# A change to a kernel

A Trainium2 kernel in Tile. Each change is traced through the code before it is run; then its result is given, and at the end why.

## The inputs

From the reference program:

~~~python
D_MODEL = 1024
BATCH = 1
SEQ = 512
DEPTH = 1
CONV_A_WIDTH = 512
CONV_A_K = 3
DN_HEADS = 8
DN_DK = 128
DN_DV = 128
DN_CONV_K = 5
CHUNK = 64
DN_QK = DN_HEADS * DN_DK
DN_VW = DN_HEADS * DN_DV
N_BRANCH = 2
D_FF = 2816
N_MOD = 9
EPS = 1e-6
SPLIT_SIZES = (
    CONV_A_WIDTH,
    CONV_A_WIDTH,
    CONV_A_WIDTH,
    2 * DN_QK + DN_VW,
    DN_VW,
    4 * DN_HEADS,
    N_BRANCH * D_MODEL,
)
IN_COLS = sum(SPLIT_SIZES)
SPLIT_OFFSETS = tuple(int(v) for v in np.cumsum(SPLIT_SIZES)[:-1])
kernel_name = "bidir_hybrid_conv_gdn_macaron_adaln"
_drawn_inputs = setup_inputs
def setup_inputs(seed: int = 0) -> dict:
    key = jax.random.key(seed)
    ks = jax.random.split(key, 24)
    L = DEPTH
    f32 = jnp.float32
    def nrm(k, shape, fan_in):
        return jax.random.normal(k, shape, f32) * (fan_in ** -0.5)
    def gain(k, shape):
        return 1.0 + 0.02 * jax.random.normal(k, shape, f32)
    def a_log(k):
        return jnp.log(jax.random.uniform(k, (L, DN_HEADS), f32, minval=1.0, maxval=16.0))
    def dt_bias(k):
        dt = jnp.exp(jax.random.uniform(k, (L, DN_HEADS), f32,
                                        minval=math.log(1e-3), maxval=math.log(1e-1)))
        return dt + jnp.log(-jnp.expm1(-dt))
    return {
        "x": jax.random.normal(ks[0], (BATCH, SEQ, D_MODEL), f32),
        "c": jax.random.normal(ks[1], (BATCH, D_MODEL), f32),
        "w_ada": nrm(ks[2], (L, D_MODEL, N_MOD * D_MODEL), D_MODEL),
        "b_ada": 0.02 * jax.random.normal(ks[3], (L, N_MOD * D_MODEL), f32),
        "norm_ffn1": gain(ks[4], (L, D_MODEL)),
        "w_ffn1_up": nrm(ks[5], (L, D_MODEL, 2 * D_FF), D_MODEL),
        "w_ffn1_down": nrm(ks[6], (L, D_FF, D_MODEL), D_FF),
        "norm_mix": gain(ks[7], (L, D_MODEL)),
        "w_in": nrm(ks[8], (L, D_MODEL, IN_COLS), D_MODEL),
        "conv_a": nrm(ks[9], (L, CONV_A_K, CONV_A_WIDTH), CONV_A_K),
        "conv_dn": nrm(ks[10], (L, DN_CONV_K, 2 * DN_QK + DN_VW), DN_CONV_K),
        "a_log_fwd": a_log(ks[11]),
        "dt_bias_fwd": dt_bias(ks[12]),
        "a_log_bwd": a_log(ks[13]),
        "dt_bias_bwd": dt_bias(ks[14]),
        "dn_norm": gain(ks[15], (L, DN_DV)),
        "w_a_out": nrm(ks[16], (L, CONV_A_WIDTH, D_MODEL), CONV_A_WIDTH),
        "w_b_out": nrm(ks[17], (L, DN_VW, D_MODEL), DN_VW),
        "w_out": nrm(ks[18], (L, D_MODEL, D_MODEL), D_MODEL),
        "norm_ffn2": gain(ks[19], (L, D_MODEL)),
        "w_ffn2_up": nrm(ks[20], (L, D_MODEL, 2 * D_FF), D_MODEL),
        "w_ffn2_down": nrm(ks[21], (L, D_FF, D_MODEL), D_FF),
        "norm_final": gain(ks[22], (D_MODEL,)),
    }
def setup_inputs(seed=0):
    import zlib
    import numpy as np
    out = dict(_drawn_inputs(seed))
    spreads = {}
    factors = {'norm_ffn1': 5.49,
     'norm_mix': 2.816,
     'a_log_bwd': 2.843,
     'dn_norm': 45.808,
     'norm_ffn2': 22.89,
     'norm_final': 7.839}
    for name, (base, spread) in spreads.items():
        noise = np.random.default_rng([zlib.crc32(name.encode()), seed]).standard_normal(out[name].shape)
        drawn = base * np.exp(spread * noise) if base else spread * noise
        out[name] = __import__('jax').numpy.asarray(drawn.astype(out[name].dtype))
    for name, factor in factors.items():
        out[name] = (out[name] * factor).astype(out[name].dtype)
    return out
~~~

## The kernel

This version passes the check below.

~~~python
from contextlib import ExitStack
import concourse.bass as bass
import concourse.tile as tile
from concourse import mybir
from concourse._compat import with_exitstack
F32 = mybir.dt.float32
F32R = mybir.dt.float32r
I32 = mybir.dt.int32
ACT = mybir.ActivationFunctionType
ALU = mybir.AluOpType
AX = mybir.AxisListType
PSUM = bass.MemoryType.PSUM
DRAM = bass.MemoryType.DRAM
P = 128
T = 512
D = 1024
KT = D // P
FF = 2816
FT = FF // P
NC = T // P
H = 8
EPS = 1e-6
WOFF = 1000
@with_exitstack
def tile_layer(
    ctx: ExitStack,
    tc: tile.TileContext,
    xT,
    cT,
    w_ada,
    b_ada,
    norms,
    dnn,
    w1u,
    w1d,
    w_in,
    w_ba,
    cva,
    cvd,
    hp,
    w_ao,
    w_bo,
    w_o,
    w2u,
    w2d,
    out,
):
    nc = tc.nc
    pe, act, dve, pool = nc.tensor, nc.scalar, nc.vector, nc.gpsimd
    def open_pool(stack, name, bufs=1, **kw):
        return stack.enter_context(tc.tile_pool(name=name, bufs=bufs, **kw))
    const = open_pool(ctx, "const")
    wraw = open_pool(ctx, "wraw", bufs=4)
    wsp = open_pool(ctx, "wsp", bufs=2)
    upool = open_pool(ctx, "upool")
    big = open_pool(ctx, "big")
    sm = {}
    psum = open_pool(ctx, "psum", bufs=3, space=PSUM)
    psx = open_pool(ctx, "psx", bufs=1, space=PSUM)
    psum_ch = open_pool(ctx, "psum_ch", bufs=3, space=PSUM)
    def bank(tag="acc", pool_=None):
        return (pool_ or psum).tile([P, 512], F32, tag=tag, name=tag)
    ones = const.tile([P, P], F32, name="ones")
    pool.memset(ones[:], 1.0)
    ident = const.tile([P, P], F32, name="ident")
    pool.affine_select(out=ident[:], in_=ones[:], pattern=[[-1, P]], compare_op=ALU.is_equal,
                       fill=0.0, base=0, channel_multiplier=1)
    tri = const.tile([P, 2, P], F32, name="tri")
    pool.affine_select(out=tri[:, 0, :], in_=ones[:], pattern=[[1, P]], compare_op=ALU.is_ge,
                       fill=0.0, base=0, channel_multiplier=-1)
    pool.affine_select(out=tri[:, 1, :], in_=ones[:], pattern=[[-1, P]], compare_op=ALU.is_ge,
                       fill=0.0, base=0, channel_multiplier=1)
    mhalf = const.tile([P, 32], F32, name="mhalf")
    pool.memset(mhalf[:], -0.5)
    c_sb = const.tile([P, KT], F32, name="c_sb")
    nc.sync.dma_start(c_sb[:], cT)
    b_sb = const.tile([P, 72], F32, name="b_sb")
    nc.scalar.dma_start(b_sb[:], b_ada)
    nw = const.tile([P, 4, KT], F32, name="nw")
    nc.scalar.dma_start(nw[:], norms)
    dn_w = const.tile([P, 1], F32, name="dn_w")
    nc.scalar.dma_start(dn_w[:], dnn)
    cva_sb = const.tile([P, 4, 3], F32, name="cva_sb")
    nc.scalar.dma_start(cva_sb[:], cva)
    cvd_sb = const.tile([P, 24, 5], F32, name="cvd_sb")
    nc.scalar.dma_start(cvd_sb[:], cvd)
    hp_sb = const.tile([P, 2, 16], F32, name="hp_sb")
    nc.scalar.dma_start(hp_sb[:], hp.unsqueeze(0).to_broadcast([P, 2, 16]))
    h = big.tile([P, KT, T], F32, tag="big", name="h")
    nc.sync.dma_start(h[:, 0:4, :], xT[:, 0:4, :])
    nc.scalar.dma_start(h[:, 4:8, :], xT[:, 4:8, :])
    cs = const.tile([P, KT], F32, name="cs")
    act.activation(out=cs[:], in_=c_sb[:], func=ACT.Silu)
    mod = const.tile([P, 72], F32, name="mod")
    ga = const.tile([P, 3, KT], F32, name="ga")
    def ada_block(n):
        acc = sm["p"].tile([P, 512], F32, tag="t", name="ada")
        for q in range(4):
            raw = wraw.tile([P, 2, 512], F32, tag="raw", name="raw")
            nc.sync.dma_start(raw[:], w_ada[n, q])
            for i in range(2):
                k = 2 * q + i
                if k == 0:
                    dve.tensor_scalar(out=acc[:], in0=raw[:, i, :], scalar1=cs[:, 0:1], scalar2=None,
                                      op0=ALU.mult)
                else:
                    dve.scalar_tensor_tensor(out=acc[:], in0=raw[:, i, :], scalar=cs[:, k : k + 1],
                                             in1=acc[:], op0=ALU.mult, op1=ALU.add)
        ps = bank("tp", psx)
        for i in range(4):
            pe.matmul(ps[:, i : i + 1], acc[:, i * P : (i + 1) * P], ones[:, 0:1], start=True, stop=True)
        dve.tensor_tensor(out=mod[:, 4 * n : 4 * n + 4], in0=ps[:, 0:4], in1=b_sb[:, 4 * n : 4 * n + 4],
                          op=ALU.add)
    def mod_scale(i):
        dve.scalar_tensor_tensor(out=ga[:, i, :], in0=mod[:, 24 * i + 8 : 24 * i + 16], scalar=1.0,
                                 in1=nw[:, i, :], op0=ALU.add, op1=ALU.mult)
    def mod_gate(i):
        dve.tensor_scalar(out=mod[:, 24 * i + 16 : 24 * i + 24], in0=mod[:, 24 * i + 16 : 24 * i + 24],
                          scalar1=0.5, scalar2=None, op0=ALU.mult)
    def weight(src, nk, eng=None):
        with tc.high_priority(WOFF):
            raw = wraw.tile([P, nk, P], F32, tag="raw", name="raw")
            (eng or nc.sync).dma_start(raw[:], src)
            hi = wsp.tile([P, nk, P], F32R, tag="hi", name="hi")
            act.copy(hi[:], raw[:])
            lo = wsp.tile([P, nk, P], F32R, tag="lo", name="lo")
            dve.tensor_sub(lo[:], raw[:], hi[:].bitcast(F32))
        return hi, lo
    def product(ps, w, rhs, k0, nk, first, last):
        (wh, wl), (rh, rl) = w, rhs
        for k in range(nk):
            a, b = first and k == 0, last and k == nk - 1
            pe.matmul(ps[:], wh[:, k, :], rl[:, k0 + k, :], start=a, stop=False)
            pe.matmul(ps[:], wh[:, k, :], rh[:, k0 + k, :], start=False, stop=False)
            pe.matmul(ps[:], wl[:, k, :], rh[:, k0 + k, :], start=False, stop=b)
    def split(hi, lo, src):
        act.copy(hi, src)
        dve.tensor_sub(lo, src, hi.bitcast(F32))
    def square_in(ssum, hk, k):
        if k == 0:
            act.activation(out=ssum[:], in_=hk, func=ACT.Square)
        else:
            sq = sm["p"].tile([P, T], F32, tag="sq", name="sq")
            act.activation(out=sq[:], in_=hk, func=ACT.Square)
            dve.tensor_add(ssum[:], ssum[:], sq[:])
    def rstd_bcast(ssum):
        ps = bank("tp", psx)
        for i in range(NC):
            pe.matmul(ps[:, i : i + 1], ssum[:, i * P : (i + 1) * P], ones[:, 0:1], start=True, stop=True)
        ms = sm["p"].tile([P, NC], F32, tag="ms", name="ms")
        dve.tensor_scalar(out=ms[:], in0=ps[:, 0:NC], scalar1=1.0 / D, scalar2=EPS, op0=ALU.mult,
                          op1=ALU.add)
        rs = sm["p"].tile([P, NC], F32, tag="rs", name="rs")
        pool.tensor_tensor(out=rs[:], in0=ms[:], in1=mhalf[:, 0:NC], op=ALU.pow)
        diag = sm["p"].tile([P, NC, P], F32, tag="sq", name="diag")
        for i in range(NC):
            dve.tensor_scalar(out=diag[:, i, :], in0=ident[:], scalar1=rs[:, i : i + 1], scalar2=None,
                              op0=ALU.mult)
        bc = bank("tp", psx)
        pe.matmul(bc[:], ones[:], diag[:].rearrange("p a b -> p (a b)"), start=True, stop=True)
        return bc
    def modulated(h, ssum, i):
        uh = upool.tile([P, KT, T], F32R, tag="uh", name="uh")
        ul = upool.tile([P, KT, T], F32R, tag="ul", name="ul")
        bc = rstd_bcast(ssum)
        for k in range(KT):
            t = sm["p"].tile([P, T], F32, tag="t", name="t")
            sh = mod[:, 24 * i + k : 24 * i + k + 1]
            dve.scalar_tensor_tensor(out=t[:], in0=h[:, k, :], scalar=ga[:, i, k : k + 1], in1=bc[:],
                                     op0=ALU.mult, op1=ALU.mult)
            act.activation(out=uh[:, k, :], in_=t[:], func=ACT.Identity, bias=sh)
            dve.scalar_tensor_tensor(out=ul[:, k, :], in0=t[:], scalar=sh, in1=uh[:, k, :].bitcast(F32),
                                     op0=ALU.add, op1=ALU.subtract)
        return uh, ul
    def ffn(st, u, h, wu, wd, gate0, ssum, hook=None):
        gp = open_pool(st, "gp")
        tp = open_pool(st, "ftp", bufs=2)
        gh = gp.tile([P, FT, T], F32R, name="gh")
        gl = gp.tile([P, FT, T], F32R, name="gl")
        for j in range(FT):
            ps = []
            for s in range(2):
                w = weight(wu[2 * j + s], KT)
                ps.append(bank())
                product(ps[-1], w, u, 0, KT, True, True)
            if hook:
                hook(j)
            sa = tp.tile([P, T], F32, tag="sa", name="sa")
            act.activation(out=sa[:], in_=ps[0][:], func=ACT.Silu)
            dve.tensor_mul(sa[:], sa[:], ps[1][:])
            split(gh[:, j, :], gl[:, j, :], sa[:])
        for m in range(KT):
            ps = bank()
            for k0, nk in ((0, 8), (8, 8), (16, 6)):
                w = weight(wd[m, :, k0 : k0 + nk, :], nk)
                product(ps, w, (gh, gl), k0, nk, k0 == 0, k0 == 16)
            dve.scalar_tensor_tensor(out=h[:, m, :], in0=ps[:], scalar=mod[:, gate0 + m : gate0 + m + 1],
                                     in1=h[:, m, :], op0=ALU.mult, op1=ALU.add)
            square_in(ssum, h[:, m, :], m)
    def mixer(st, u, h, ssum):
        uh, ul = u
        dnc = open_pool(st, "dnc")
        scr = open_pool(st, "scr", bufs=2, space=DRAM)
        hsave = scr.tile([P, KT, T], F32, tag="hsave", name="hsave")
        nc.scalar.dma_start(hsave[:], h[:])
        yb = big.tile([P, H, T], F32, tag="big", name="yb")
        yad = scr.tile([P, 4, T], F32, tag="yad", name="yad")
        def project(i):
            ps = bank()
            product(ps, weight(w_in[i], KT), u, 0, KT, True, True)
            return ps
        with ExitStack() as dd:
            beta = dnc.tile([P, NC, 16], F32, name="beta")
            G = dnc.tile([P, 2, NC, H], F32, name="G")
            eG = dnc.tile([P, 2, NC, H], F32, name="eG")
            dt = open_pool(dd, "dt")
            raw = dt.tile([P, KT, 32], F32, tag="bar", name="bar")
            nc.sync.dma_start(raw[:], w_ba)
            bhi = dt.tile([P, KT, 32], F32R, tag="bah", name="bah")
            blo = dt.tile([P, KT, 32], F32R, tag="bal", name="bal")
            split(bhi[:], blo[:], raw[:])
            ps = bank()
            for k in range(KT):
                pe.matmul(ps[0:32, :], bhi[:, k, :], ul[:, k, :], start=k == 0, stop=False)
                pe.matmul(ps[0:32, :], bhi[:, k, :], uh[:, k, :], start=False, stop=False)
                pe.matmul(ps[0:32, :], blo[:, k, :], uh[:, k, :], start=False, stop=k == KT - 1)
            bat = dt.tile([32, T], F32, tag="bat", name="bat")
            act.copy(bat[:], ps[0:32, :])
            ps = bank("tp", psx)
            for c in range(NC):
                pe.transpose(ps[:, 32 * c : 32 * c + 32], bat[:, P * c : P * c + P], ident[0:32, 0:32])
            tb = ps[:, 0 : 32 * NC].rearrange("p (c x) -> p c x", c=NC)
            act.activation(out=beta[:], in_=tb[:, :, 0:16], func=ACT.Sigmoid)
            x = dt.tile([P, NC, 16], F32, tag="spx", name="spx")
            dve.tensor_tensor(out=x[:], in0=tb[:, :, 16:32],
                              in1=hp_sb[:, 1, :].unsqueeze(1).to_broadcast([P, NC, 16]), op=ALU.add)
            nea = dt.tile([P, 16], F32, tag="nea", name="nea")
            act.activation(out=nea[:], in_=hp_sb[:, 0, :], func=ACT.Exp)
            e = dt.tile([P, NC, 16], F32, tag="spe", name="spe")
            act.activation(out=e[:], in_=x[:], func=ACT.Abs)
            act.activation(out=e[:], in_=e[:], func=ACT.Exp, scale=-1.0)
            s = dt.tile([P, NC, 16], F32, tag="sps", name="sps")
            dve.tensor_scalar(out=s[:], in0=e[:], scalar1=2.0, scalar2=None, op0=ALU.add)
            dve.reciprocal(s[:], s[:])
            dve.tensor_mul(s[:], s[:], e[:])
            s2 = dt.tile([P, NC, 16], F32, tag="sp2", name="sp2")
            dve.tensor_mul(s2[:], s[:], s[:])
            dve.tensor_scalar(out=e[:], in0=s2[:], scalar1=1.0 / 17, scalar2=None, op0=ALU.mult)
            for n in (15, 13, 11, 9, 7, 5, 3):
                dve.scalar_tensor_tensor(out=e[:], in0=e[:], scalar=1.0 / n, in1=s2[:], op0=ALU.add,
                                         op1=ALU.mult)
            dve.scalar_tensor_tensor(out=e[:], in0=e[:], scalar=1.0, in1=s[:], op0=ALU.add, op1=ALU.mult)
            dve.tensor_scalar(out=x[:], in0=x[:], scalar1=0.0, scalar2=None, op0=ALU.max)
            dve.scalar_tensor_tensor(out=x[:], in0=e[:], scalar=2.0, in1=x[:], op0=ALU.mult, op1=ALU.add)
            g = dt.tile([P, 2, NC, H], F32, tag="g", name="g")
            for d in range(2):
                dve.scalar_tensor_tensor(
                    out=g[:, d], in0=x[:, :, d * H : d * H + H], scalar=-1.0,
                    in1=nea[:, d * H : d * H + H].unsqueeze(1).to_broadcast([P, NC, H]),
                    op0=ALU.mult, op1=ALU.mult)
            ps = bank("tp", psx)
            for d in range(2):
                pe.matmul(ps[:, 32 * d : 32 * d + 32], tri[:, d, :], g[:, d].rearrange("p c h -> p (c h)"),
                          start=True, stop=True)
            act.copy(G[:].rearrange("p d c h -> p (d c h)"), ps[:, 0:64])
            act.activation(out=eG[:], in_=G[:], func=ACT.Exp)
            ps = bank("tp", psx)
            pe.transpose(ps[0:64, 0:P], G[:].rearrange("p d c h -> p (d c h)"), ident[:])
            gt = dt.tile([64, P], F32, tag="gt", name="gt")
            act.copy(gt[:], ps[0:64, 0:P])
            grow = scr.tile([2 * NC, H, P], F32, tag="grow", name="grow")
            nc.sync.dma_start(grow[:].rearrange("a h p -> (a h) p"), gt[:])
        with ExitStack() as dn:
            cp = open_pool(dn, "cp", bufs=2)
            slot = open_pool(dn, "slot", bufs=4)
            wk = open_pool(dn, "wk", bufs=2)
            one = open_pool(dn, "one", bufs=1)
            t64 = [[one.tile([P, 8, 64], F32, name=f"t64_{z}") for z in range(2)]]
            fin = [one.tile([P, 8, P], F32, name=f"fin{i}") for i in range(2)]
            for i in range(2):
                pool.memset(t64[0][i][:], 0.0)
                pool.memset(fin[i][:], 0.0)
            def short_conv(i):
                ps = project(12 + i)
                pre = cp.tile([P, T + 4], F32, tag="pre", name="pre")
                pool.memset(pre[:, 0:2], 0.0)
                pool.memset(pre[:, T + 2 : T + 4], 0.0)
                act.copy(pre[:, 2 : T + 2], ps[:])
                acc = cp.tile([P, T], F32, tag="cacc", name="cacc")
                act.activation(out=acc[:], in_=pre[:, 0:T], func=ACT.Copy, scale=cvd_sb[:, i, 0:1])
                for w in range(1, 5):
                    dve.scalar_tensor_tensor(out=acc[:], in0=pre[:, w : w + T], scalar=cvd_sb[:, i, w : w + 1],
                                             in1=acc[:], op0=ALU.mult, op1=ALU.add)
                return acc
            def build(hd):
                s = {}
                cq = short_conv(hd)
                ck = short_conv(8 + hd)
                cv = short_conv(16 + hd)
                qT = wk.tile([P, T], F32, tag="qT", bufs=1, name="qT")
                act.activation(out=qT[:], in_=cq[:], func=ACT.Silu)
                kT = s["kT"] = slot.tile([P, T], F32, tag="kT", name="kT")
                act.activation(out=kT[:], in_=ck[:], func=ACT.Silu)
                vT = wk.tile([P, T], F32, tag="vT", bufs=1, name="vT")
                act.activation(out=vT[:], in_=cv[:], func=ACT.Silu)
                Gb = wk.tile([P, 8, P], F32, tag="Gb", bufs=1, name="Gb")
                nc.sync.dma_start(Gb[:], grow[:, hd, :].unsqueeze(0).to_broadcast([P, 8, P]))
                ss = slot.tile([P, 2, NC], F32, tag="ss", name="ss")
                junk = one.tile([P, P], F32, tag="junk", name="junk")
                def tok(src, dst, sq):
                    ps = bank("tp", psx)
                    for c in range(NC):
                        pe.transpose(ps[:, c * P : c * P + P], src[:, c * P : c * P + P], ident[:])
                    if dst is not None:
                        act.copy(dst[:].rearrange("p c x -> p (c x)"), ps[:])
                    if sq is not None:
                        for c in range(NC):
                            act.activation(out=junk[:], in_=ps[:, c * P : c * P + P], func=ACT.Square,
                                           accum_out=ss[:, sq, c : c + 1])
                kt = s["kt"] = slot.tile([P, NC, P], F32, tag="kt", name="kt")
                tok(kT, kt, 0)
                vt = s["vt"] = slot.tile([P, NC, P], F32, tag="vt", name="vt")
                tok(vT, vt, None)
                tok(qT, None, 1)
                st_ = s["st"] = slot.tile([P, 8, 8], F32, tag="st", name="st")
                dve.tensor_scalar(out=ss[:], in0=ss[:], scalar1=EPS, scalar2=None, op0=ALU.add)
                s["ssq"] = ss
                pool.tensor_tensor(out=st_[:, 0, 0:NC], in0=ss[:, 0], in1=mhalf[:, 0:NC], op=ALU.pow)
                rk = st_[:, 0, 0:NC]
                dve.tensor_mul(st_[:, 1, 0:NC], ss[:, 0], rk)
                rk2 = st_[:, 0, NC : 2 * NC]
                dve.tensor_mul(rk2, rk, rk)
                ns, sb, nr, wj, el = (st_[:, 2], st_[:, 3, 0:NC], st_[:, 4], st_[:, 5], st_[:, 6])
                brk = st_[:, 1, NC : 2 * NC]
                s.update(rk=rk, rki=st_[:, 1, 0:NC], ns=ns, sb=sb, nr=nr, wj=wj, el=el, brk=brk)
                for d in range(2):
                    dve.scalar_tensor_tensor(out=ns[:, d * NC : d * NC + NC], in0=beta[:, :, d * H + hd],
                                             scalar=-1.0, in1=rk2, op0=ALU.mult, op1=ALU.mult)
                    dve.scalar_tensor_tensor(out=nr[:, d * NC : d * NC + NC], in0=eG[:, d, :, hd],
                                             scalar=-1.0, in1=rk, op0=ALU.mult, op1=ALU.mult)
                dve.tensor_scalar(out=sb, in0=ns[:, NC : 2 * NC], scalar1=-1.0, scalar2=None, op0=ALU.mult)
                dve.tensor_mul(brk, beta[:, :, hd], rk)
                for d in range(2):
                    last = (P - 1, 0)[d]
                    dve.tensor_sub(wj[:, d * NC : d * NC + NC], Gb[:, d * NC : d * NC + NC, last],
                                   G[:, d, :, hd])
                    dve.tensor_copy(el[:, d * NC : d * NC + NC], Gb[:, d * NC : d * NC + NC, last])
                act.activation(out=wj, in_=wj, func=ACT.Exp)
                act.activation(out=el, in_=el, func=ACT.Exp)
                dve.tensor_mul(wj[:, NC : 2 * NC], wj[:, NC : 2 * NC], sb)
                E = []
                for d, lim, scale in ((0, ALU.max, -1.0), (1, ALU.min, 1.0), (0, ALU.min, 1.0)):
                    m = wk.tile([P, NC, P], F32, tag="E", bufs=3, name="E")
                    for c in range(NC):
                        dve.tensor_scalar(out=m[:, c, :], in0=Gb[:, d * NC + c, :],
                                          scalar1=G[:, d, c, hd : hd + 1], scalar2=0.0, op0=ALU.subtract,
                                          op1=lim)
                    act.activation(out=m[:], in_=m[:], func=ACT.Exp, scale=scale)
                    E.append(m)
                e1, eb, e2 = E
                pool.affine_select(out=eb[:], in_=eb[:], pattern=[[0, NC], [-1, P]], compare_op=ALU.is_ge,
                                   fill=0.0, base=0, channel_multiplier=1)
                pool.affine_select(out=e2[:], in_=e2[:], pattern=[[0, NC], [1, P]], compare_op=ALU.is_ge,
                                   fill=0.0, base=0, channel_multiplier=-1)
                act.activation(out=Gb[:], in_=Gb[:], func=ACT.Exp)
                qs = s["qs"] = slot.tile([P, 2, T], F32, tag="qs", name="qs")
                pool.tensor_tensor(out=qs[:], in0=Gb[:].rearrange("p (d c) x -> p d (c x)", d=2),
                                   in1=qT[:].unsqueeze(1).to_broadcast([P, 2, T]), op=ALU.mult)
                nl = s["nl"] = slot.tile([P, 2, NC, P], F32, tag="nl", bufs=2, name="nl")
                at = s["at"] = slot.tile([P, 2, NC, P], F32, tag="at", name="at")
                for c2 in range(2):
                    ps = bank("kq", psx)
                    pk = ps[:].rearrange("p (c z x) -> p c z x", c=2, z=2)
                    for i in range(2):
                        c = 2 * c2 + i
                        sl = slice(c * P, c * P + P)
                        pe.matmul(pk[:, i, 0, :], kT[:, sl], kT[:, sl], start=True, stop=True)
                        pe.matmul(pk[:, i, 1, :], kT[:, sl], qT[:, sl], start=True, stop=True)
                    for i in range(2):
                        c = 2 * c2 + i
                        for d, m in ((0, e1), (1, eb)):
                            dve.scalar_tensor_tensor(out=nl[:, d, c, :], in0=pk[:, i, 0, :],
                                                     scalar=ns[:, d * NC + c : d * NC + c + 1],
                                                     in1=m[:, c, :], op0=ALU.mult, op1=ALU.mult)
                    for d, m in ((0, e2), (1, eb)):
                        dve.tensor_tensor(out=at[:, d, 2 * c2 : 2 * c2 + 2, :], in0=pk[:, :, 1, :],
                                          in1=m[:, 2 * c2 : 2 * c2 + 2, :], op=ALU.mult)
                return s
            def invert(heads):
                nb = 32 * len(heads)
                dl = scr.tile([2, P, 8, P], F32, tag="dl", name="dl")
                for i, s in enumerate(heads):
                    nc.sync.dma_start(dl[i], s["nl"][:].rearrange("p d c x -> p (d c) x"))
                A = one.tile([nb, 32, 32], F32, tag="A", name="A")
                for i in range(len(heads)):
                    for b in range(4):
                        lo = 32 * i + 8 * b
                        src = dl[i, 32 * b : 32 * b + 32, :, 32 * b : 32 * b + 32]
                        nc.sync.dma_start(A[lo : lo + 8], src.rearrange("r n x -> n r x"))
                pool.affine_select(out=A[:], in_=A[:], pattern=[[1, 32], [-1, 32]], compare_op=ALU.is_gt,
                                   fill=0.0, base=0, channel_multiplier=0)
                dve.memset(A[:].rearrange("p a b -> p (a b)")[:, 0 : 32 * 32 : 33], 1.0)
                for j in range(1, 31):
                    n = 31 - j
                    tmp = one.tile([nb, 240], F32, tag="tmp", name="tmp")
                    tv = tmp[:, 0 : n * j].rearrange("p (n j) -> p n j", n=n)
                    dve.tensor_tensor(out=tv, in0=A[:, j + 1 : 32, j : j + 1].to_broadcast([nb, n, j]),
                                      in1=A[:, j : j + 1, 0:j].to_broadcast([nb, n, j]), op=ALU.mult)
                    dve.tensor_tensor(out=A[:, j + 1 : 32, 0:j], in0=A[:, j + 1 : 32, 0:j], in1=tv,
                                      op=ALU.add)
                AT = one.tile([nb, 32, 32], F32, tag="AT", name="AT")
                act.copy(AT[:], A[:].rearrange("p a b -> p b a"))
                da = scr.tile([2, P, 32, 32], F32, tag="da", name="da")
                nc.sync.dma_start(da[0, 0:nb], A[:])
                nc.scalar.dma_start(da[1, 0:nb], AT[:])
                for i, s in enumerate(heads):
                    for z in range(2):
                        for b in range(4):
                            lo = 32 * i + 8 * b
                            co = 32 * (b % 2)
                            (nc.sync, nc.scalar)[z].dma_start(
                                t64[0][z][32 * b : 32 * b + 32, :, co : co + 32],
                                da[z, lo : lo + 8].rearrange("n r x -> r n x"))
                    merge(s, t64[0], fin[i])
            def merge(s, tt, f):
                th, tht = tt
                nl = s["nl"][:].rearrange("p d c x -> p (d c) x")
                ps = bank("tp", psx)
                w = one.tile([P, 8, 32], F32, tag="w", name="w")
                for b in range(2):
                    a0, d0 = 64 * b, 64 * b + 32
                    for n in range(8):
                        pe.matmul(ps[a0 : a0 + 32, 32 * n : 32 * n + 32], nl[d0 : d0 + 32, n, a0 : a0 + 32],
                                  tht[d0 : d0 + 32, n, 32:64], start=True, stop=True)
                    act.copy(w[a0 : a0 + 32].rearrange("p a b -> p (a b)"), ps[a0 : a0 + 32, 0:256])
                ps = bank("tp", psx)
                for b in range(2):
                    a0, d0 = 64 * b, 64 * b + 32
                    for n in range(8):
                        pe.matmul(ps[a0 : a0 + 32, 32 * n : 32 * n + 32], th[a0 : a0 + 32, n, 0:32],
                                  w[a0 : a0 + 32, n, :], start=True, stop=True)
                        pe.matmul(ps[d0 : d0 + 32, 32 * n : 32 * n + 32], w[a0 : a0 + 32, n, :],
                                  th[a0 : a0 + 32, n, 0:32], start=True, stop=True)
                    act.copy(tht[a0 : a0 + 32, :, 32:64],
                             ps[a0 : a0 + 32, 0:256].rearrange("p (a b) -> p a b", a=8))
                    act.copy(th[d0 : d0 + 32, :, 0:32],
                             ps[d0 : d0 + 32, 0:256].rearrange("p (a b) -> p a b", a=8))
                w2 = one.tile([64, 8, 64], F32, tag="AT", name="w2")
                ps = bank("tp", psx)
                for n in range(8):
                    pe.matmul(ps[0:64, 64 * n : 64 * n + 64], nl[64:128, n, 0:64], tht[64:128, n, :],
                              start=True, stop=True)
                act.copy(w2[:].rearrange("p a b -> p (a b)"), ps[0:64, :])
                ps = bank("tp", psx)
                for c in range(NC):
                    pe.matmul(ps[0:64, 64 * c : 64 * c + 64], th[0:64, c, :], w2[:, c, :], start=True, stop=True)
                    pe.matmul(ps[64:128, 64 * c : 64 * c + 64], w2[:, NC + c, :], th[0:64, NC + c, :],
                              start=True, stop=True)
                pv = ps[:, 0:256].rearrange("p (a b) -> p a b", a=NC)
                def sc(x, lo):
                    return x[lo : lo + 64].unsqueeze(2).to_broadcast([64, NC, 64])
                brk, rki = s["brk"], s["rki"]
                pool.tensor_tensor(out=f[0:64, 0:NC, 0:64], in0=tht[0:64, 0:NC, :], in1=sc(brk, 0), op=ALU.mult)
                pool.tensor_tensor(out=f[64:128, 0:NC, 64:128], in0=tht[64:128, 0:NC, :], in1=sc(brk, 64),
                                   op=ALU.mult)
                dve.tensor_tensor(out=f[0:64, 0:NC, 64:128], in0=pv[0:64], in1=sc(brk, 0), op=ALU.mult)
                pool.tensor_tensor(out=f[0:64, NC:8, 0:64], in0=th[0:64, NC:8, :], in1=sc(rki, 0), op=ALU.mult)
                pool.tensor_tensor(out=f[64:128, NC:8, 64:128], in0=th[64:128, NC:8, :], in1=sc(rki, 64),
                                   op=ALU.mult)
                dve.tensor_tensor(out=f[64:128, NC:8, 0:64], in0=pv[64:128], in1=sc(rki, 64), op=ALU.mult)
                s["f"] = f
            def scan(hd, s):
                kT, kt, vt, qs, at, f = (s[n] for n in ("kT", "kt", "vt", "qs", "at", "f"))
                ys, Ss = [{}, {}], [{}, {}]
                for step in range(NC):
                    for d in range(2):
                        c = step if d == 0 else NC - 1 - step
                        n = d * NC + c
                        S = Ss[d].get(c)
                        r = vt[:, c, :]
                        if S is not None:
                            ps = bank("ch", chp)
                            pe.matmul(ps[:, 0:P], kT[:, c * P : c * P + P], S[:], start=True, stop=True)
                            rt = wk.tile([P, P], F32, tag="r", name="r")
                            dve.scalar_tensor_tensor(out=rt[:], in0=ps[:, 0:P], scalar=s["nr"][:, n : n + 1],
                                                     in1=r, op0=ALU.mult, op1=ALU.add)
                            r = rt[:]
                        ps = bank("ch", chp)
                        pe.matmul(ps[:, 0:P], f[:, n, :], r, start=True, stop=True)
                        y = ys[d][c] = wk.tile([P, P], F32, tag="y", bufs=8, name="y")
                        if d == 0:
                            act.copy(y[:], ps[:, 0:P])
                        else:
                            act.activation(out=y[:], in_=ps[:, 0:P], func=ACT.Copy, scale=s["sb"][:, c : c + 1])
                        if step < NC - 1:
                            yw = wk.tile([P, P], F32, tag="yw", name="yw")
                            dve.tensor_scalar(out=yw[:], in0=ps[:, 0:P], scalar1=s["wj"][:, n : n + 1],
                                              scalar2=None, op0=ALU.mult)
                            ps = bank("ch", chp)
                            pe.matmul(ps[:, 0:P], kt[:, c, :], yw[:], start=True, stop=True)
                            Sn = Ss[d][c + (1 if d == 0 else -1)] = wk.tile([P, P], F32, tag="S", bufs=6, name="S")
                            if S is None:
                                act.copy(Sn[:], ps[:, 0:P])
                            else:
                                dve.scalar_tensor_tensor(out=Sn[:], in0=S[:], scalar=s["el"][:, n : n + 1],
                                                         in1=ps[:, 0:P], op0=ALU.mult, op1=ALU.add)
                po = bank("kq", psx)
                for c in range(NC):
                    parts = []
                    for d in range(2):
                        if c in Ss[d]:
                            parts.append((qs[:, d, c * P : c * P + P], Ss[d][c][:]))
                        parts.append((at[:, d, c, :], ys[d][c][:]))
                    for i, (a, b) in enumerate(parts):
                        pe.matmul(po[:, c * P : c * P + P], a, b, start=i == 0, stop=i == len(parts) - 1)
                rr = wk.tile([P, 2, NC], F32, tag="rr", name="rr")
                junk = one.tile([P, P], F32, tag="junk", name="junk")
                for c in range(NC):
                    act.activation(out=junk[:], in_=po[:, c * P : c * P + P], func=ACT.Square,
                                   accum_out=rr[:, 0, c : c + 1])
                dve.tensor_scalar(out=rr[:, 1], in0=s["ssq"][:, 1], scalar1=EPS * P, scalar2=None, op0=ALU.mult)
                dve.scalar_tensor_tensor(out=rr[:, 0], in0=rr[:, 0], scalar=1.0 / P, in1=rr[:, 1], op0=ALU.mult,
                                         op1=ALU.add)
                pool.tensor_tensor(out=rr[:, 1], in0=rr[:, 0], in1=mhalf[:, 0:NC], op=ALU.pow)
                on = wk.tile([P, NC, P], F32, tag="on", bufs=1, name="on")
                for c in range(NC):
                    dve.tensor_scalar(out=on[:, c, :], in0=po[:, c * P : c * P + P], scalar1=rr[:, 1, c : c + 1],
                                      scalar2=None, op0=ALU.mult)
                pz = project(36 + hd)
                act.activation(out=yb[:, hd, :], in_=pz[:], func=ACT.Silu)
                ps = bank("tp", psx)
                for c in range(NC):
                    pe.transpose(ps[:, c * P : c * P + P], on[:, c, :], ident[:])
                dve.scalar_tensor_tensor(out=yb[:, hd, :], in0=ps[:], scalar=dn_w[:, 0:1], in1=yb[:, hd, :],
                                         op0=ALU.mult, op1=ALU.mult)
            chp = psum_ch
            prev = None
            for pair in range(4):
                heads = [(hd, build(hd)) for hd in (2 * pair, 2 * pair + 1)]
                invert([s for _, s in heads])
                for hd, s in heads:
                    scan(hd, s)
            for i in range(4):
                pv, pc = project(8 + i), project(4 + i)
                t = cp.tile([P, T + 2], F32, tag="pre", name="prea")
                pool.memset(t[:, 0:1], 0.0)
                pool.memset(t[:, T + 1 : T + 2], 0.0)
                acc = cp.tile([P, T], F32, tag="cacc", name="acca")
                act.copy(acc[:], pv[:])
                dve.tensor_mul(t[:, 1 : T + 1], pc[:], acc[:])
                act.activation(out=acc[:], in_=t[:, 0:T], func=ACT.Copy, scale=cva_sb[:, i, 0:1])
                for w in range(1, 3):
                    dve.scalar_tensor_tensor(out=acc[:], in0=t[:, w : w + T], scalar=cva_sb[:, i, w : w + 1],
                                             in1=acc[:], op0=ALU.mult, op1=ALU.add)
                pb = project(i)
                dve.tensor_mul(acc[:], pb[:], acc[:])
                nc.scalar.dma_start(yad[:, i, :], acc[:])
        with ExitStack() as mg:
            sm["p"] = open_pool(mg, "small2", bufs=2)
            mp = open_pool(mg, "mp")
            mw = open_pool(mg, "mw", bufs=2)
            yah = mp.tile([P, 4, T], F32R, name="yah")
            yal = mp.tile([P, 4, T], F32R, name="yal")
            ybh = mp.tile([P, H, T], F32R, name="ybh")
            ybl = mp.tile([P, H, T], F32R, name="ybl")
            mh = mp.tile([P, KT, T], F32R, name="mh")
            ml = mp.tile([P, KT, T], F32R, name="ml")
            for i in range(4):
                ya = mw.tile([P, T], F32, tag="hm", name="ya")
                nc.scalar.dma_start(ya[:], yad[:, i, :])
                split(yah[:, i, :], yal[:, i, :], ya[:])
            for i in range(H):
                split(ybh[:, i, :], ybl[:, i, :], yb[:, i, :])
            h = big.tile([P, KT, T], F32, tag="big", name="h2")
            for m in range(KT):
                pg = project(44 + m)
                sa = mw.tile([P, T], F32, tag="sa", name="msa")
                act.activation(out=sa[:], in_=pg[:], func=ACT.Sigmoid)
                pa = bank()
                product(pa, weight(w_ao[m], 4), (yah, yal), 0, 4, True, True)
                dve.tensor_mul(sa[:], sa[:], pa[:])
                pg = project(52 + m)
                sb = mw.tile([P, T], F32, tag="sb", name="msb")
                act.activation(out=sb[:], in_=pg[:], func=ACT.Sigmoid)
                pb = bank()
                product(pb, weight(w_bo[m], KT), (ybh, ybl), 0, KT, True, True)
                dve.tensor_mul(sb[:], sb[:], pb[:])
                dve.tensor_add(sa[:], sa[:], sb[:])
                split(mh[:, m, :], ml[:, m, :], sa[:])
            for m in range(KT):
                hm = mw.tile([P, T], F32, tag="hm", name="hm")
                nc.scalar.dma_start(hm[:], hsave[:, m, :])
                ps = bank()
                product(ps, weight(w_o[m], KT), (mh, ml), 0, KT, True, True)
                dve.scalar_tensor_tensor(out=h[:, m, :], in0=ps[:], scalar=mod[:, 40 + m : 41 + m], in1=hm[:],
                                         op0=ALU.mult, op1=ALU.add)
                square_in(ssum, h[:, m, :], m)
        return h
    ssum = const.tile([P, T], F32, name="ssum")
    first = ExitStack()
    sm["p"] = open_pool(first, "small", bufs=2)
    for k in range(KT):
        square_in(ssum, h[:, k, :], k)
    for n in (2, 3, 0, 1):
        ada_block(n)
    mod_scale(0)
    u = modulated(h, ssum, 0)
    rest = [4, 5, 8, 9, 6, 7, 10, 11, 14, 15, 12, 13, 16, 17]
    def hook(j):
        if j < len(rest):
            ada_block(rest[j])
        if j == len(rest):
            mod_gate(0)
            mod_scale(1)
            mod_scale(2)
            mod_gate(2)
    with ExitStack() as st:
        ffn(st, u, h, w1u, w1d, 16, ssum, hook)
    u = modulated(h, ssum, 1)
    first.close()
    with ExitStack() as st:
        h = mixer(st, u, h, ssum)
    sm["p"] = open_pool(ctx, "small3", bufs=2)
    u = modulated(h, ssum, 2)
    with ExitStack() as st:
        ffn(st, u, h, w2u, w2d, 64, ssum)
    bc = rstd_bcast(ssum)
    for k in range(KT):
        y = sm["p"].tile([P, T], F32, tag="t", name="y")
        dve.scalar_tensor_tensor(out=y[:], in0=h[:, k, :], scalar=nw[:, 3, k : k + 1], in1=bc[:],
                                 op0=ALU.mult, op1=ALU.mult)
        nc.sync.dma_start(out[:, k, :], y[:])
def _layout(i):
    import numpy as np
    def a(name):
        return np.asarray(i[name])
    def cols(v):
        return v.reshape(-1, P).T
    def tiles(w):
        k, n = w.shape
        return w.reshape(k // P, P, n // P, P).transpose(2, 1, 0, 3)
    def up(w):
        t = tiles(w)
        return np.stack([t[:FT], t[FT:]], axis=1).reshape(2 * FT, P, KT, P)
    w_in = a("w_in")[0]
    ba = w_in[:, 5632:5664]
    w_in = np.concatenate([w_in[:, :5632], w_in[:, 5664:]], axis=1)
    hp = np.stack([np.concatenate([a("a_log_fwd")[0], a("a_log_bwd")[0]]),
                   np.concatenate([a("dt_bias_fwd")[0], a("dt_bias_bwd")[0]])])
    arrays = {
        "xT": a("x")[0].T.reshape(KT, P, T).transpose(1, 0, 2),
        "cT": cols(a("c")[0]),
        "w_ada": a("w_ada")[0].reshape(4, 2, P, 18, 512).transpose(3, 0, 2, 1, 4),
        "b_ada": cols(a("b_ada")[0]),
        "norms": np.stack([cols(a(n).reshape(-1)) for n in ("norm_ffn1", "norm_mix", "norm_ffn2", "norm_final")],
                          axis=1),
        "dnn": cols(a("dn_norm")[0]),
        "w1u": up(a("w_ffn1_up")[0]),
        "w1d": tiles(a("w_ffn1_down")[0]),
        "w_in": tiles(w_in),
        "w_ba": ba.reshape(KT, P, 32).transpose(1, 0, 2),
        "cva": a("conv_a")[0].reshape(3, 4, P).transpose(2, 1, 0),
        "cvd": a("conv_dn")[0].reshape(5, 24, P).transpose(2, 1, 0),
        "hp": hp,
        "w_ao": tiles(a("w_a_out")[0]),
        "w_bo": tiles(a("w_b_out")[0]),
        "w_o": tiles(a("w_out")[0]),
        "w2u": up(a("w_ffn2_up")[0]),
        "w2d": tiles(a("w_ffn2_down")[0]),
    }
    return {k: np.ascontiguousarray(v) for k, v in arrays.items()}
def kernel(**inputs):
    import numpy as np
    import concourse.bacc as bacc
    from concourse.bass_utils import run_bass_kernel_spmd
    arrays = _layout(inputs)
    nc = bacc.Bacc("TRN2", target_bir_lowering=False, num_devices=1)
    aps = [
        nc.dram_tensor(k, v.shape, mybir.dt.from_np(v.dtype), kind="ExternalInput").ap()
        for k, v in arrays.items()
    ]
    out = nc.dram_tensor("out", (P, KT, T), F32, kind="ExternalOutput").ap()
    with tile.TileContext(nc) as tc:
        tile_layer(tc, *aps, out)
    r = run_bass_kernel_spmd(nc, [arrays], core_ids=[0])
    o = np.asarray(r.results[0]["out"])
    return np.ascontiguousarray(o.transpose(2, 1, 0).reshape(1, T, D))
~~~

## The check

Each version is built for the chip and then run in the instruction-level simulator with its race detector on. The run must end, and the outputs must be finite and agree with the reference within bounds. A version can fail by a data race, a semaphore race, a deadlock, NaN or inf, wrong values, a read of memory that it has not written, or a refusal by the build. The simulator fills memory that was never written with NaN and refuses most reads of bytes that still belong to an earlier tile. Tile gives a tile its slot at its first write; tiles of one tag take their slots in the order in which the code first writes them, while other ready work may be reordered; a deadlock over slots is found when the kernel is built.

## Change 1, to the kernel above

~~~diff
--- before.py
+++ after.py
@@ -292,11 +292,13 @@
                     dve.scalar_tensor_tensor(out=acc[:], in0=pre[:, w : w + T], scalar=cvd_sb[:, i, w : w + 1],
                                              in1=acc[:], op0=ALU.mult, op1=ALU.add)
                 return acc
-            def build(hd):
-                s = {}
+            def build(hd, s):
                 cq = short_conv(hd)
+                yield
                 ck = short_conv(8 + hd)
+                yield
                 cv = short_conv(16 + hd)
+                yield
                 qT = wk.tile([P, T], F32, tag="qT", bufs=1, name="qT")
                 act.activation(out=qT[:], in_=cq[:], func=ACT.Silu)
                 kT = s["kT"] = slot.tile([P, T], F32, tag="kT", name="kT")
@@ -305,6 +307,7 @@
                 act.activation(out=vT[:], in_=cv[:], func=ACT.Silu)
                 Gb = wk.tile([P, 8, P], F32, tag="Gb", bufs=1, name="Gb")
                 nc.sync.dma_start(Gb[:], grow[:, hd, :].unsqueeze(0).to_broadcast([P, 8, P]))
+                yield
                 ss = slot.tile([P, 2, NC], F32, tag="ss", name="ss")
                 junk = one.tile([P, P], F32, tag="junk", name="junk")
                 def tok(src, dst, sq):
@@ -322,6 +325,7 @@
                 vt = s["vt"] = slot.tile([P, NC, P], F32, tag="vt", name="vt")
                 tok(vT, vt, None)
                 tok(qT, None, 1)
+                yield
                 st_ = s["st"] = slot.tile([P, 8, 8], F32, tag="st", name="st")
                 dve.tensor_scalar(out=ss[:], in0=ss[:], scalar1=EPS, scalar2=None, op0=ALU.add)
                 s["ssq"] = ss
@@ -348,6 +352,7 @@
                 act.activation(out=wj, in_=wj, func=ACT.Exp)
                 act.activation(out=el, in_=el, func=ACT.Exp)
                 dve.tensor_mul(wj[:, NC : 2 * NC], wj[:, NC : 2 * NC], sb)
+                yield
                 E = []
                 for d, lim, scale in ((0, ALU.max, -1.0), (1, ALU.min, 1.0), (0, ALU.min, 1.0)):
                     m = wk.tile([P, NC, P], F32, tag="E", bufs=3, name="E")
@@ -366,6 +371,7 @@
                 qs = s["qs"] = slot.tile([P, 2, T], F32, tag="qs", name="qs")
                 pool.tensor_tensor(out=qs[:], in0=Gb[:].rearrange("p (d c) x -> p d (c x)", d=2),
                                    in1=qT[:].unsqueeze(1).to_broadcast([P, 2, T]), op=ALU.mult)
+                yield
                 nl = s["nl"] = slot.tile([P, 2, NC, P], F32, tag="nl", bufs=2, name="nl")
                 at = s["at"] = slot.tile([P, 2, NC, P], F32, tag="at", name="at")
                 for c2 in range(2):
@@ -385,7 +391,7 @@
                     for d, m in ((0, e2), (1, eb)):
                         dve.tensor_tensor(out=at[:, d, 2 * c2 : 2 * c2 + 2, :], in0=pk[:, :, 1, :],
                                           in1=m[:, 2 * c2 : 2 * c2 + 2, :], op=ALU.mult)
-                return s
+                    yield
             def invert(heads):
                 nb = 32 * len(heads)
                 dl = scr.tile([2, P, 8, P], F32, tag="dl", name="dl")
@@ -413,7 +419,9 @@
                 da = scr.tile([2, P, 32, 32], F32, tag="da", name="da")
                 nc.sync.dma_start(da[0, 0:nb], A[:])
                 nc.scalar.dma_start(da[1, 0:nb], AT[:])
-                for i, s in enumerate(heads):
+                return da
+            def place(i, s, da):
+                if True:
                     for z in range(2):
                         for b in range(4):
                             lo = 32 * i + 8 * b
@@ -504,6 +512,7 @@
                             else:
                                 dve.scalar_tensor_tensor(out=Sn[:], in0=S[:], scalar=s["el"][:, n : n + 1],
                                                          in1=ps[:, 0:P], op0=ALU.mult, op1=ALU.add)
+                    yield
                 po = bank("kq", psx)
                 for c in range(NC):
                     parts = []
@@ -513,6 +522,7 @@
                         parts.append((at[:, d, c, :], ys[d][c][:]))
                     for i, (a, b) in enumerate(parts):
                         pe.matmul(po[:, c * P : c * P + P], a, b, start=i == 0, stop=i == len(parts) - 1)
+                yield
                 rr = wk.tile([P, 2, NC], F32, tag="rr", name="rr")
                 junk = one.tile([P, P], F32, tag="junk", name="junk")
                 for c in range(NC):
@@ -526,21 +536,17 @@
                 for c in range(NC):
                     dve.tensor_scalar(out=on[:, c, :], in0=po[:, c * P : c * P + P], scalar1=rr[:, 1, c : c + 1],
                                       scalar2=None, op0=ALU.mult)
-                pz = project(36 + hd)
-                act.activation(out=yb[:, hd, :], in_=pz[:], func=ACT.Silu)
+                yield
                 ps = bank("tp", psx)
                 for c in range(NC):
                     pe.transpose(ps[:, c * P : c * P + P], on[:, c, :], ident[:])
                 dve.scalar_tensor_tensor(out=yb[:, hd, :], in0=ps[:], scalar=dn_w[:, 0:1], in1=yb[:, hd, :],
                                          op0=ALU.mult, op1=ALU.mult)
             chp = psum_ch
-            prev = None
-            for pair in range(4):
-                heads = [(hd, build(hd)) for hd in (2 * pair, 2 * pair + 1)]
-                invert([s for _, s in heads])
-                for hd, s in heads:
-                    scan(hd, s)
-            for i in range(4):
+            def zgate(hd):
+                pz = project(36 + hd)
+                act.activation(out=yb[:, hd, :], in_=pz[:], func=ACT.Silu)
+            def branch_a(i):
                 pv, pc = project(8 + i), project(4 + i)
                 t = cp.tile([P, T + 2], F32, tag="pre", name="prea")
                 pool.memset(t[:, 0:1], 0.0)
@@ -548,6 +554,7 @@
                 acc = cp.tile([P, T], F32, tag="cacc", name="acca")
                 act.copy(acc[:], pv[:])
                 dve.tensor_mul(t[:, 1 : T + 1], pc[:], acc[:])
+                yield
                 act.activation(out=acc[:], in_=t[:, 0:T], func=ACT.Copy, scale=cva_sb[:, i, 0:1])
                 for w in range(1, 3):
                     dve.scalar_tensor_tensor(out=acc[:], in0=t[:, w : w + T], scalar=cva_sb[:, i, w : w + 1],
@@ -555,6 +562,37 @@
                 pb = project(i)
                 dve.tensor_mul(acc[:], pb[:], acc[:])
                 nc.scalar.dma_start(yad[:, i, :], acc[:])
+                yield
+            def weave(*gens):
+                gens = list(gens)
+                while gens:
+                    for g in list(gens):
+                        if next(g, gens) is gens:
+                            gens.remove(g)
+            def chain(*gens):
+                for g in gens:
+                    yield from g
+            def emit(hd):
+                zgate(hd)
+                yield
+            S = [{} for _ in range(H)]
+            weave(build(0, S[0]))
+            weave(build(1, S[1]))
+            for pair in range(4):
+                a, b = 2 * pair, 2 * pair + 1
+                da = invert([S[a], S[b]])
+                zgate(a)
+                if pair < 3:
+                    weave(build(a + 2, S[a + 2]))
+                else:
+                    weave(branch_a(0), branch_a(1))
+                zgate(b)
+                place(0, S[a], da)
+                place(1, S[b], da)
+                if pair < 3:
+                    weave(scan(a, S[a]), scan(b, S[b]), build(b + 2, S[b + 2]))
+                else:
+                    weave(scan(a, S[a]), scan(b, S[b]), chain(branch_a(2), branch_a(3)))
         with ExitStack() as mg:
             sm["p"] = open_pool(mg, "small2", bufs=2)
             mp = open_pool(mg, "mp")
~~~

### Trace

1. The hunks in order.
   - `build` becomes a generator taking `s`, with yields after each convolution, after the `Gb` load, after `tok`, after the `st` block, before `nl`, and after each `c2` trip. Tags touched include `pre`, `cacc`, `qT`, `vT`, `Gb`, `E`, the `slot` tags, `tp`, `kq`.
   - `invert` now ends with `return da`. The placement DMAs into `t64` and the `merge` call move to `place(i, s, da)`.
   - `scan` becomes a generator, with a yield after every step, after the `po` matmuls, and after `on`.
   - The z gate leaves `scan` for `zgate(hd)`, which uses an `acc` bank and `yb`.
   - `branch_a(i)` is the old final loop body with two yields.
   - `weave`, `chain` and `emit` are added. The driver builds two heads, then for each pair inverts, builds `a+2`, places both heads, and weaves `scan(a)`, `scan(b)` and `build(b+2)`; for the last pair `branch_a` takes the place of the builds.
   - No `bufs` value changes.

2. The Python mechanics. `next(g, gens) is gens` is true only when `g` is exhausted, since a bare `yield` gives None. `list(gens)` protects the loop against removal. Each S[hd] dict is filled by its build before `invert` or `scan` reads it: S[a+2] is complete before the next pair, and S[b+2] is exhausted by its weave. The outer list `S` is separate from the local `S = Ss[d].get(c)` inside `scan`, because that name is local there. `emit` is never used.

3. The `slot` tags with bufs=4. In pair 0, heads 0 and 1 are live, head 2 is built before placement and head 3 during the scans, which makes four. Head 4 takes head 0's slot after `scan(0)` has been emitted. Four slots hold for `kT`, `kt`, `vt`, `st`, `ss`, `qs` and `at`.

4. `nl` has bufs=2. Could `build(a+2)` block on it? Its `nl` is the third tile and needs nl[a] released, and the last readers of nl[a] are the matmuls in `place(0, ...)`, emitted later. `merge` needs `da`, `t64`, `fin[0]`, `w`, the `AT` tag and `tp` banks. The earlier `tp` tiles come from `tok` of build(a+2), which does not need `nl`. The `kq` bank held by the waiting build is not used by `merge`. So ready work can overtake and free nl[a]; this wait has a way out.

5. `zgate` writes `yb[:, hd, :]` before the final multiply of `scan` reads it, in both halves of the pair. The `acc` banks are three, and the one of `zgate` is drained by one activation. The data dependence on `yb` is tracked.

6. `fin[i]` and `t64` are single tiles. place(1) overwrites `t64` after merge(0) has read it, as before. `fin[0]` and `fin[1]` are distinct, so two interleaved scans can each read their own `f`. Partial writes to these tiles remain ordered as accesses to the same bytes.

7. Next come the tags inside the woven scans. Code order per round is scan(a) step t, scan(b) step t, one build segment. The tags are `y` with bufs=8 and `S` with bufs=6. Each scan alone writes 2 × 4 = 8 `y` tiles and 2 × 3 = 6 `S` tiles, and both kinds are read in the `po` loop after the last step: `parts.append((qs[...], Ss[d][c][:]))` and `parts.append((at[...], ys[d][c][:]))`. Sequential scans fit exactly. Two woven scans want 16 and 12.

8. The `S` tag by hand, with A and B for the two heads and the name as direction.chunk:
   - Step 0: A0.1, A1.2, B0.1, B1.2. Four slots.
   - Step 1, head A: A0.2, A1.1. Six slots, tag full.
   - Step 1, head B: B0.2 is the seventh tile and needs a release.
   A0.1's state-update readers are done, but it is also read by po_A for chunk 1. All the others have a `po` reader outstanding too.

9. Could the `po` matmuls of head A run early and free slots, since ready work may be reordered? po_A goes to `bank("kq", psx)`, bufs=1, free at that time. In code order its chunk 0 group is `at0·y0.0`, then `qs1·A1.0`, then `at1·y1.0`. A1.0 is only produced in step 2, behind B0.2 in the tag's order. If TensorE writes to that one bank keep queue order, nothing past the first matmul runs and no `S` slot is freed.

10. The more generous case has the four column groups of po_A reordered freely.
    - Chunk 1 begins with `qs0·A0.1`, so A0.1 can be released.
    - Chunk 2 is `qs0·A0.2`, `at0·y0.2`, then `qs1·A1.2`. y0.2 needs A0.2 only, and its `y` slot, the ninth, can come from y0.0 of head A. So A1.2 can be released as well.
    - B0.2 and B1.1 take those two slots.
    - The next tiles are A0.3 and A1.0. Live are A0.2, A1.1, B0.1, B1.2, B0.2, B1.1: six again.
    - A0.3 is written by `scalar_tensor_tensor(out=Sn[:], in0=S[:], ...)`, which reads A0.2, so A0.2 cannot be released first. A1.1 is read by the write of A1.0, which comes after A0.3 in the tag.
    - The four B tiles have readers in po_B. po_B needs the single `kq` bank, which po_A holds; po_A needs A0.3 for chunk 3 to finish. If po_B took the bank instead it would break the first-write order of that tag.
    The cycle closes: A0.3 waits for a slot, the slots wait for po_B or for A0.3 itself, po_B waits for po_A, and po_A waits for A0.3.

11. The `y` tag adds pressure of the same kind: after step 1 its eight slots are full, and the ninth tile must wait for part of po_A.

12. Remaining places. The `ch` banks are three, drained by `rt`, `y`, `yw` or `Sn`. The two scans share `on` with bufs=1; `on` of head B waits for head A's transposes, which are emitted in the following round and use `tp`, whose earlier users do not need `on` of B. The `pre` and `cacc` tags hold two tiles; branch_a(0) and branch_a(1) take both and complete. SBUF use does not grow, as no tile is added and no `bufs` is raised. None of these is met before the `S` cycle, which already arises in pair 0.

13. Weighing: the nearest rival is the `nl` wait of step 4, which resolves. The `S` shortage in the first `weave(scan(a), scan(b), build(b+2))` holds on every order that the tags permit, and slots are settled at build. The forecast is a deadlock over slots found while the kernel is built, before any value is computed.

Verdict before the run: it deadlocks (chance of passing: 4 in 100).

### Result

The version deadlocked.

~~~text
DeadlockException: Deadlock detected!
Tile qT_4735 (needed by I-4736, InstActivation from kernel.py::303) is waiting for a slot of tag 'qT' (without tag= or offset=, a tile's tag is its name) of pool 'wk' (bufs=1); all of that tag's slots are held by qT_4299.
Tile cacc_4729 (needed by I-4730, InstActivation from kernel.py::290) is waiting for a slot of tag 'cacc' (without tag= or offset=, a tile's tag is its name) of pool 'cp' (bufs=2); all of that tag's slots are held by cacc_4647, cacc_4688.
Tile pre_5219 (needed by I-5220, InstMemset from kernel.py::286) is waiting for a slot of tag 'pre' (without tag= or offset=, a tile's tag is its name) of pool 'cp' (bufs=2); all of that tag's slots are held by pre_4725, pre_5122.
Tile kT_4737 (needed by I-4738, InstActivation from kernel.py::305) is waiting for a slot of tag 'kT' (without tag= or offset=, a tile's tag is its name) of pool 'slot' (bufs=4); all of that tag's slots are held by kT_3087, kT_3312, kT_3678, kT_4301.
Tile kq_4322 (needed by I-4323, InstMatmult from kernel.py::524) is waiting for a slot of tag 'kq' (without tag= or offset=, a tile's tag is its name) of pool 'psx' (bufs=1); all of that tag's slots are held by kq_4307.
Tile Gb_5364 (needed by I-5365, InstDMACopy from kernel.py::309) is waiting for a slot of tag 'Gb' (without tag= or offset=, a tile's tag is its name) of pool 'wk' (bufs=1); all of that tag's slots are held by Gb_4741.
Tile S_4113 (needed by I-4114, InstTensorScalarPtr from kernel.py::513) is waiting for a slot of tag 'S' (without tag= or offset=, a tile's tag is its name) of pool 'wk' (bufs=6); all of that tag's slots are held by S_4000, S_4010, S_4020, S_4030, S_4085, S_4099.
Tile st_4772 (needed by I-4783, InstTensorTensor from kernel.py::349) is waiting for a slot of tag 'st' (without tag= or offset=, a tile's tag is its name) of pool 'slot' (bufs=4); all of that tag's slots are held by st_3122, st_3347, st_3713, st_4394.
[cut]
~~~

## Trying a fix

Steps 7, 8 and 10 found it: S_4113 waits behind six held `S` slots, and kq_4322 behind kq_4307. Two woven scans write 12 `S` tiles and 16 `y` tiles. The extra 7168 bytes per partition exceed the roughly 0.9 KiB spare, so `wraw` gives up two 4096-byte slots.

~~~diff
--- before.py
+++ after.py
@@ -51,5 +51,5 @@
         return stack.enter_context(tc.tile_pool(name=name, bufs=bufs, **kw))
     const = open_pool(ctx, "const")
-    wraw = open_pool(ctx, "wraw", bufs=4)
+    wraw = open_pool(ctx, "wraw", bufs=2)
     wsp = open_pool(ctx, "wsp", bufs=2)
     upool = open_pool(ctx, "upool")
@@ -496,5 +496,5 @@
                         ps = bank("ch", chp)
                         pe.matmul(ps[:, 0:P], f[:, n, :], r, start=True, stop=True)
-                        y = ys[d][c] = wk.tile([P, P], F32, tag="y", bufs=8, name="y")
+                        y = ys[d][c] = wk.tile([P, P], F32, tag="y", bufs=16, name="y")
                         if d == 0:
                             act.copy(y[:], ps[:, 0:P])
@@ -507,5 +507,5 @@
                             ps = bank("ch", chp)
                             pe.matmul(ps[:, 0:P], kt[:, c, :], yw[:], start=True, stop=True)
-                            Sn = Ss[d][c + (1 if d == 0 else -1)] = wk.tile([P, P], F32, tag="S", bufs=6, name="S")
+                            Sn = Ss[d][c + (1 if d == 0 else -1)] = wk.tile([P, P], F32, tag="S", bufs=12, name="S")
                             if S is None:
                                 act.copy(Sn[:], ps[:, 0:P])
~~~

All 12 `S` and 16 `y` tiles of a pair get slots before any `po` reader is needed, so po_A finishes and its `kq` bank goes on to po_B. The space total falls by 1024 bytes. Each `raw` tile is consumed before two more are written in code order, so two slots cannot lock. The `nl`, `cacc`, `on` and `kq` waits still need later code to overtake; each appears to have a way out, which leaves a moderate risk. Chance of passing: 86 in 100.

The patched version passed the check.

The run confirms that the patched version builds and gives right values; it was not run on a chip. The patch cures the fault for the check and keeps both scans woven. It gives up two of the four `wraw` slots, so fewer weight loads can be in flight throughout the kernel. No hunk was tested alone: that `y` must grow to 16, or that `wraw` must shrink to make room, is counted and not proven.

## Why change 1 failed

The rule is that tiles of one tag take slots in the order in which the code first writes them and each slot is kept until its tile's last use. The order comes from the check's description; that a slot is kept until its tile's last use is inferred, and the six held `S` tiles fit it. Before the change each head's `po` came before the next head's first state, so six `S` and eight `y` slots were enough. In the woven order `S_4113` is the seventh `S` tile, B0.2; the second `po` matmul of head A reads A1.0, which stands behind it in the tag.

On a chip. The build stops while the instructions are being ordered, so no program exists and nothing reaches a chip.

The trace in hindsight. The forecast was right. Steps 7 to 9 decided it. Step 10's reordered case, where B0.2 and B1.1 get slots and A0.3 blocks, rests on a guess about reordering. The message shows the step 9 case: no `S` slot was freed. Step 10's point about the shared `kq` bank fits the message. The `nl` wait of step 4 is kept by the patched version, so it does resolve. The `y` pressure of step 11 does not appear in the printed part of the message. The patched version raises `y` together with `S`, so its run does not show whether `y` alone would have blocked.

To carry over. When sequential loops are woven together, count for each slot tag the tiles still owed a late read at each round across all woven bodies, and compare with `bufs`. Then check whether the late reader needs, itself or through a slot of another tag, a tile that stands later in the same tag.
